# A change to a kernel

A Trainium2 kernel in raw Bass. Each change is traced through the code before it is run; then its result is given, and at the end why.

## The inputs

From the reference program:

~~~python
D_MODEL = 1024
BATCH = 1
SEQ = 512
DEPTH = 1
CTX_LEN = 256
GRID_W = 64
D_MIX = D_MODEL
HEAD_DIM = 64
ATT_HEADS = 8
ATT_KV_HEADS = 2
GQA_GROUP = ATT_HEADS // ATT_KV_HEADS
D_ATT = ATT_HEADS * HEAD_DIM
D_ATT_KV = ATT_KV_HEADS * HEAD_DIM
ATT_SCALE = HEAD_DIM ** -0.5
ROPE_THETA = 10000.0
ROPE_PAIRS = HEAD_DIM // 4
Q_BLOCK = 128
RWKV_HEADS = 8
RWKV_HEAD = 64
D_RWKV = RWKV_HEADS * RWKV_HEAD
D_DECAY_LORA = 64
D_AAA_LORA = 64
D_GATE_LORA = 128
D_RWKV_IN = 3 * D_RWKV + D_DECAY_LORA + D_AAA_LORA + D_GATE_LORA
D_IN = D_ATT + 2 * D_ATT_KV + D_RWKV_IN
ATT_CUTS = (D_ATT, D_ATT + D_ATT_KV, D_ATT + 2 * D_ATT_KV)
RWKV_CUTS = (D_RWKV, 2 * D_RWKV, 3 * D_RWKV, 3 * D_RWKV + D_DECAY_LORA,
             3 * D_RWKV + D_DECAY_LORA + D_AAA_LORA)
N_EXPERTS = 16
CAPACITY_FACTOR = 2
D_EXPERT = D_MODEL
N_MOD = 6
LN_EPS = 1e-5
RMS_EPS = 1e-6
GN_EPS = 64e-5
L2_EPS = 1e-12
ALPHA = (2.0 * DEPTH) ** 0.25
BETA = (8.0 * DEPTH) ** -0.25
DEPTH_2 = 2
N_HEADS_DIL = 6
def setup_inputs(seed=0):
    out = dict(first_inputs(seed))
    for name, value in second_inputs(seed + 1).items():
        if name != "x":
            out[name + "_2"] = value
    return out
def setup_inputs(seed=0):
    import zlib
    import numpy as np
    out = dict(_drawn_inputs(seed))
    spreads = {}
    factors = {'q_gain': 8.0,
     'k_gain': 8.0,
     'decay_up': 8.0,
     'lnx_g': 4.031,
     'lnx_b': 8.0,
     'diff_subln_gain_2': 4.851}
    for name, (base, spread) in spreads.items():
        noise = np.random.default_rng([zlib.crc32(name.encode()), seed]).standard_normal(out[name].shape)
        drawn = base * np.exp(spread * noise) if base else spread * noise
        out[name] = __import__('jax').numpy.asarray(drawn.astype(out[name].dtype))
    for name, factor in factors.items():
        out[name] = (out[name] * factor).astype(out[name].dtype)
    return out
~~~

## The kernel

This version passes the check below. Parts that the changes do not touch are left out, as marked.

~~~python
from contextlib import ExitStack
import math
import numpy as np
# ... lines 4 to 9 stand in the diff
P = 128
D = 1024
KD = D // P
T, TC = 512, 256
NT, NTC = T // P, TC // P
NTA = NT + NTC
NALL = T + TC
HD = 64
NH, NKV = 8, 2
NE, CAP = 16, 64
NRW = 14
FF = 2816
NF = FF // P
# ... lines 23 to 25 left out
SLOT = 4096
RING = 4
NEG = -1.0e30
def constants():
    t = np.arange(P)
    ident = np.eye(P, dtype=np.float32)
    cum = np.zeros((2, P, 258), np.float32)
# ... lines 33 to 35 left out
    first = (s <= mid) * 1.0
    cum[0, :, 0:128] = (s <= q) * 1.0 - first
# ... lines 38 to 60 left out
    before = np.zeros((P, NT, T), np.float32)
# ... lines 62 to 66 left out
    mult = np.zeros(rel.shape)
# ... lines 68 to 76 left out
    return {"k_ident": ident, "k_cum": cum, "k_gram": gram, "k_lev": lev, "k_ones2": ones2,
            "k_hsel": hsel, "k_rope": rope, "k_before": before, "k_slots": slots,
            "k_bias": np.ascontiguousarray(bias), "k_sb": np.ascontiguousarray(sb)}
class Marks:
    def __init__(self, known, final):
        self.known, self.now, self.final, self.sems = known, {}, final, {}
    def past(self, *key):
        lane, n = self.known.get(key, ("pe", 0))
        assert not self.final or key in self.known, key
        return self.sems[lane], n
class Lane:
    def __init__(self, name, engine, sem, marks):
        self.name, self.engine, self.sem, self.marks = name, engine, sem, marks
        self.wait_ge = engine.wait_ge
        self.n = 0
    def did(self, ins, *key):
        self.n += 1
        if key:
            self.marks.now[key] = (self.name, self.n)
    def name_last(self, *key):
        self.marks.now[key] = (self.name, self.n)
    def own(self):
        return self.sem, self.n
def build(nc, a, out, known, final, upto, debug):
    ctx = ExitStack()
    marks = Marks(known, final)
    with ctx:
# ... lines 104 to 120 stand in the diff
            def take(self, *shape):
                r = region(self.at, *shape)
                self.at += int(np.prod(shape))
                assert self.at <= self.end, ("arena", self.at, self.end)
                return r
            def branch(self):
                return Stack(self.at, self.end)
        lanes = {}
        for name, eng in (("pe", nc.tensor), ("act", nc.scalar), ("dve", nc.vector), ("pool", nc.gpsimd),
                          ("sp", nc.sync)):
# ... lines 131 to 134 left out
        ring_full = [sem(f"ring_full{i}") for i in range(RING)]
# ... lines 136 to 138 left out
        past = marks.past
        V, S, TE, G = nc.vector, nc.scalar, nc.tensor, nc.gpsimd
        views = {"final_x": None}
        def program(l_):
            me = l_
            n_loads, smalls, stages = [0], {}, []
            slot_fills = [0] * RING
            keep = Stack(RING * SLOT)
            def stream_many(parts):
                n = n_loads[0]
                n_loads[0] += 1
                at, views_ = (n % RING) * SLOT, []
                if me.name == "sp" and n >= RING:
                    me.wait_ge(*past("freed", n - RING))
                for shape, src in parts:
                    views_.append(region(at, *shape))
                    at += int(np.prod(shape))
                    if me.name == "sp":
                        me.engine.dma_start(views_[-1], src).then_inc(ring_full[n % RING], 16)
                slot_fills[n % RING] += 16 * len(parts)
                return (n, slot_fills[n % RING]), views_
            def stream(src, shape):
                n, v = stream_many([(shape, src)])
                return n, v[0]
            def hold_stream(after):
                if me.name == "sp":
                    for e in ("pe", "act", "dve", "pool"):
                        me.wait_ge(*past("end", after, e))
            def small(key, pairs, after=None):
                smalls[key] = (small_in[len(smalls)], 16 * len(pairs))
                if me.name == "sp":
                    if after:
                        for e in ("pe", "act", "dve", "pool"):
                            me.wait_ge(*past("end", after, e))
                    for dst, src in pairs:
                        me.engine.dma_start(dst, src).then_inc(smalls[key][0], 16)
            def stage(name, **fns):
                if me.name == "sp":
                    stages.append(name)
                    return
                fn = fns.get(me.name)
                if fn is not None:
                    if stages:
                        for other in ("pe", "act", "dve", "pool"):
                            me.wait_ge(*past("end", stages[-1], other))
# ... lines 184 to 190 stand in the diff
                            l.wait_ge(*past(name, "read", i - 8))
                        for n in g.get("loads", ()):
                            l.wait_ge(ring_full[n[0] % RING], n[1])
                        for k in g.get("have", ()):
# ... lines 195 to 200 stand in the diff
                            if m[0] == "t":
                                ins = TE.transpose(m[1](bank), m[2], m[3])
                            else:
                                ins = TE.matmul(m[1](bank), m[2], m[3], start=m[4], stop=m[5])
# ... lines 205 to 215 stand in the diff
                            if g["by"] == who:
                                l.wait_ge(*past(name, "made", i))
                                g["read"](l, banks[:, i % 8, :])
                                l.name_last(name, "read", i)
                        extra = act_extra if who == "act" else dve_extra
                        if extra:
                            extra(l)
                    return f
                stage(name, pe=f_pe, act=reader("act"), dve=reader("dve"), pool=pool_fn)
            def copy_out(dst, view=lambda b: b):
                def read(l, bank):
                    if l is act:
                        l.did(S.activation(dst, view(bank), ACT.Copy).then_inc(l.sem, 1))
                    else:
                        l.did(V.tensor_copy(dst, view(bank)).then_inc(l.sem, 1))
                return read
            def acc(view, pairs):
                n = len(pairs)
                return [("m", view, x, y, i == 0, i == n - 1) for i, (x, y) in enumerate(pairs)]
            def halves(i):
# ... lines 236 to 241 stand in the diff
            gt2 = keep.take(D)
            modcol = keep.take(48, 2)
            stats = keep.take(256)
            base = keep.branch()
            m = base.branch()
            c16, sil, sg16 = m.take(P), m.take(16), m.take(16)
            modrow, brow = m.take(6 * D), m.take(6 * D)
            small("mod", [(c16[0:8, :], a["c"].rearrange("o (k p) -> (o k) p", p=P)),
                          (c16[8:16, :], a["c_ctx"].rearrange("(k p) -> k p", p=P)),
                          (brow[0:1, :], a["b_ada"]), (brow[1:2, :], a["b_ada"])])
            def silu_c_read(l, bank):
                l.did(S.activation(sg16, bank[:, 0:16], ACT.Sigmoid).then_inc(l.sem, 1), "silu_c")
            def silu_c(l):
                l.wait_ge(*past("silu_c"))
                l.did(V.tensor_tensor(sil, banks[:, 0, 0:16], sg16, ALU.mult).then_inc(l.sem, 1))
            def fill_ones(l):
                l.did(G.memset(ones, 1.0).then_inc(l.sem, 1))
            products("c_T", [{"have": ("mod", "const"), "by": "act", "read": silu_c_read,
                              "mms": [("t", lambda b: b[:, 0:16], c16[0:16, :], ident[0:16, 0:16])]}],
                     dve_extra=silu_c, pool_fn=fill_ones)
            silv = sil.rearrange("p (v k) -> p k v", k=KD)
            w_ada = a["w_ada"][0].rearrange("(k p) n -> p k n", p=P)
            groups = []
            for n in range(12):
                ln, w = stream(w_ada[:, :, n * 512:(n + 1) * 512], (KD, 512))
                cs = slice(n * 512, (n + 1) * 512)
                def read(l, bank, cs=cs):
                    l.did(V.tensor_tensor(modrow[0:2, cs], bank[0:2, :], brow[0:2, cs], ALU.add).then_inc(l.sem, 1))
# ... lines 270 to 277 left out
            groups = [{"by": "dve", "read": modcol_read,
# ... lines 279 to 285 left out
            def norm_stage(name, src, dst, tiles, need, affine=None, into=None):
# ... lines 287 to 290 left out
                def f_dve(l):
# ... lines 292 to 304 left out
                    for i in range(tiles):
                        l.did(V.tensor_scalar(dst(i), src(i), mv[:, i, 0:1], rs[:, i:i + 1], ALU.subtract, ALU.mult).then_inc(l.sem, 1))
# ... lines 307 to 320 left out
            def transpose_groups(src, dst_of, n_tiles, tile0, nk, col=None, width=P):
                gs = []
                for k in range(nk):
                    def read(l, bank, k=k):
                        v = bank[:, 0:n_tiles * P]
                        if col is None:
                            if l is act:
                                l.did(S.activation(dst_of(k), v, ACT.Copy).then_inc(l.sem, 1))
# ... lines 329 to 341 left out
            hT = m.take(KD, NALL)
# ... lines 343 to 353 left out
            hT = m.take(KD, NALL)
# ... lines 355 to 379 left out
            products("cols", [{"have": ("cols",), "by": "dve", "read": cols_read,
                               "mms": [("t", lambda b: b[:, 0:34], rows[0:34, :], ident[0:34, 0:34])]}],
                     pool_fn=pad_zero)
            w_in = a["w_in"][0].rearrange("(k p) n -> p k n", p=P)
            ws = [stream(w_in[:, :, s * 512:(s + 1) * 512], (KD, 512)) for s in range(5)]
            groups = []
# ... lines 386 to 395 left out
            for j in range(NRW):
# ... lines 397 to 399 left out
                for t0, t1, o in ((0, T, 1), (T, NALL, 3)):
                    def read(l, bank, j=j, t0=t0, t1=t1, o=o):
                        if j >= 2 and t0 == 0:
                            l.wait_ge(*past("shifted", j - 2))
                        l.did(S.activation(pb[:, j % 2, t0 + o:t1 + o], bank[:, 0:t1 - t0], ACT.Copy).then_inc(l.sem, 1),
# ... lines 405 to 422 left out
            def attention(name, heads, width, score, val, dst, scale, bufs, bias=None, lam=None, need=()):
                units = [(i, h, t) for i, h in enumerate(heads) for t in range(NT)]
# ... lines 425 to 444 left out
                def f_pe(l):
                    for k in need:
                        l.wait_ge(*smalls[k])
                    def turn(u):
                        i, h, t = units[u]
                        l.wait_ge(*past(name, "P", u))
                        for g in range((n_key[t] + 3) // 4):
                            b, c = tb_of[u, g]
                            if c >= 3:
                                l.wait_ge(*past(name, "T", *by_cnt[c - 3]))
                            for j in range(4 * g, min(4 * g + 4, n_key[t])):
                                ins = TE.transpose(banks[:, b, (j - 4 * g) * P:(j - 4 * g + 1) * P],
                                                   sb(u)[:, j * P:(j + 1) * P], ident)
                            l.did(ins.then_inc(l.sem, 1), name, "turned", u, g)
                        if t == NT - 1:
                            if i >= 1:
                                l.wait_ge(*past(name, "out", i - 1))
                            for g in range((n_key[t] + 3) // 4):
                                l.wait_ge(*past(name, "T", u, g))
                            po = HD * (h % 2)
                            for j in range(n_key[t]):
                                q0 = 0 if full else j * P
                                ins = TE.matmul(banks[po:po + HD, 7, q0:T], val(h, j), pt[:, i % 2, j, q0:T],
                                                start=(j == 0), stop=(j == n_key[t] - 1))
                            l.did(ins.then_inc(l.sem, 1), name, "pv", i)
                    ahead = 3 if nset == 1 and not full else 2
                    for u in range(len(units) + lag):
                        if u < len(units):
                            i, h, t = units[u]
                            if u >= ahead:
                                l.wait_ge(*past(name, "E", u - ahead))
                            for s, pieces in enumerate(score(h, t)):
                                w = width(t)
                                for q, k, c, n in pieces:
                                    ins = TE.matmul(sc_view(u, s, w)[:, c:c + n], q, k, start=True, stop=True)
                            l.did(ins.then_inc(l.sem, 1), name, "S", u)
                        if u >= lag:
                            turn(u - lag)
                def f_dve(l):
# ... lines 484 to 497 left out
                                                         op0=ALU.mult, op1=ALU.add).then_inc(l.sem, 1), name, "P", u)
                        else:
                            l.did(V.tensor_scalar(p1, p1, c[:, 4:5], None, ALU.mult).then_inc(l.sem, 1), name, "P", u)
                    for u in range(len(units) + 1):
                        if u < len(units):
# ... lines 503 to 506 left out
                            if u >= 3:
                                l.wait_ge(*past(name, "turned", u - 3, (n_key[units[u - 3][2]] + 3) // 4 - 1))
# ... lines 509 to 522 left out
                def f_act(l):
                    def evac(u):
                        i, h, t = units[u]
                        for g in range((n_key[t] + 3) // 4):
# ... lines 527 to 529 left out
                            m_ = min(4, n_key[t] - 4 * g)
                            l.did(S.activation(pt[:, i % 2, 4 * g:4 * g + m_, t * P:(t + 1) * P],
                                               banks[:, tb_of[u, g][0], 0:m_ * P].rearrange("p (a b) -> p a b", b=P),
                                               ACT.Copy).then_inc(l.sem, 1), name, "T", u, g)
                        if t == NT - 1:
                            l.wait_ge(*past(name, "pv", i))
                            po = HD * (h % 2)
                            l.did(S.activation(dst(h), banks[po:po + HD, 7, :], ACT.Copy).then_inc(l.sem, 1), name, "out", i)
# ... lines 538 to 552 left out
            def part_two():
# ... lines 554 to 573 left out
                def qk_dve(l):
# ... lines 575 to 600 left out
                    for t in range(NT):
# ... lines 602 to 604 left out
                        cs = tab[:, 0].unsqueeze(1).to_broadcast([P, 10, 2, 16])
# ... lines 606 to 650 left out
            def part_three():
# ... lines 652 to 671 left out
                XT = high.take(CELLS, 2, 256)
# ... lines 673 to 743 left out
                def step(n):
# ... lines 745 to 846 left out
                    def lev_pe(l):
                        def second(i, q):
# ... lines 849 to 853 left out
                            for h in range(2):
# ... lines 855 to 857 left out
                                if i < 6:
                                    ins = TE.matmul(b[:, h * 256 + P:h * 256 + 256], p1, tt, start=True, stop=True)
                            l.did(ins.then_inc(l.sem, 1), lv, "XTmade", i, q)
                        for i in range(1, 7):
                            for q in range(CELLS):
# ... lines 863 to 869 left out
                                for h in range(2):
                                    ins = TE.matmul(b[:, h * P:(h + 1) * P], Al(q)[:, h * P:(h + 1) * P], XT[:, q, h, 0:P],
                                                    start=True, stop=True)
                                l.did(ins.then_inc(l.sem, 1), lv, "P1made", i, q)
# ... lines 874 to 877 left out
                    def lev_act(l):
                        for i in range(1, 7):
                            for q in range(CELLS):
# ... lines 881 to 883 left out
                                l.did(S.activation(P1(q), banks[:, ((i - 1) * CELLS + q) % 4, 0:256], ACT.Copy).then_inc(l.sem, 1), lv, "P1", i, q)
# ... lines 885 to 894 left out
                    def seq_pe(l):
                        for d in range(2):
                            if n:
                                l.wait_ge(*past(sq_, "state", d))
                            for q in range(4 * d, 4 * d + 4):
# ... lines 900 to 902 left out
                                for h in range(2):
                                    ins = TE.matmul(banks[:, d, hd(q, h)], Gm[:, q, h, 256:384], vtm[:, order[d][n], hd(q, h)],
                                                    start=(n == 0), stop=(n == 0 or h == 1))
                            l.did(ins.then_inc(l.sem, 1), sq_, "Wmade", d)
                        for d in range(2):
                            l.wait_ge(*past(sq_, "W", d))
                            for q in range(4 * d, 4 * d + 4):
                                for h in range(2):
                                    ins = TE.matmul(banks[:, 2 + d, hd(q, h)], XT[:, q, h, 0:P], wu[:, 0, d, hd(q, h)],
                                                    start=True, stop=True)
                            l.did(ins.then_inc(l.sem, 1), sq_, "Umade", d)
                        for d in range(2):
                            l.wait_ge(*past(sq_, "U", d))
                            c = order[d][n]
                            if n < NTA - 1:
                                for q in range(4 * d, 4 * d + 4):
                                    js = slice((q % 4) * P, (q % 4 + 1) * P)
                                    TE.matmul(banks[:, 4 + d, js], BKt[:, q, 0, :], wu[:, 1, d, js], start=True, stop=False)
                                    ins = TE.matmul(banks[:, 4 + d, js], BKt[:, q, 1, :], vtm[:, c, js], start=False, stop=True)
                                l.did(ins.then_inc(l.sem, 1), sq_, "Smade", d)
                            if c < NT:
                                for q in range(4 * d, 4 * d + 4):
                                    TE.matmul(banks[:, 6 + d, (q % 4) * P:(q % 4 + 1) * P], RA[:, q, P:256], state[:, d, q % 4, :],
                                              start=True, stop=False)
                                    for h in range(2):
                                        TE.matmul(banks[:, 6 + d, hd(q, h)], Gm[:, q, h, 128:256], wu[:, 1, d, hd(q, h)],
                                                  start=False, stop=False)
                                        ins = TE.matmul(banks[:, 6 + d, hd(q, h)], Gm[:, q, h, 384:512], vtm[:, c, hd(q, h)],
                                                        start=False, stop=(h == 1))
                                l.did(ins.then_inc(l.sem, 1), sq_, "Ymade", d)
                    def seq_act(l):
                        for d in range(2):
                            l.wait_ge(*past(sq_, "Wmade", d))
                            l.did(S.activation(wu[:, 0, d, :], banks[:, d, :], ACT.Copy).then_inc(l.sem, 1), sq_, "W", d)
                        for d in range(2):
                            l.wait_ge(*past(sq_, "Umade", d))
                            l.did(S.activation(wu[:, 1, d, :], banks[:, 2 + d, :], ACT.Copy).then_inc(l.sem, 1), sq_, "U", d)
                    def seq_dve(l):
# ... lines 941 to 950 left out
                        for d in range(2):
# ... lines 952 to 964 left out
                            if c < NT:
                                l.wait_ge(*past(sq_, "Ymade", d))
                                first = order[1 - d].index(c) > n
                                if first:
                                    l.did(V.tensor_copy(ytm[:, c, :], banks[:, 6 + d, :]).then_inc(l.sem, 1))
                                else:
                                    l.did(V.tensor_tensor(ytm[:, c, :], banks[:, 6 + d, :], ytm[:, c, :], ALU.add).then_inc(l.sem, 1))
# ... lines 972 to 989 left out
                small("lnx", [(lg, a["lnx_g"].to_broadcast([P, 512])), (lb, a["lnx_b"].to_broadcast([P, 512]))],
                      after="rwkv5seq")
# ... lines 992 to 994 left out
                def gn_dve(l):
# ... lines 996 to 1000 left out
                    l.did(V.tensor_tensor(y3, y3, bc(mu8), ALU.subtract).then_inc(l.sem, 1))
# ... lines 1002 to 1026 left out
            def part_four():
                x1 = region(base.at, NT, D)
                xin_at, gt_at, y_at, hid_at = (base.at + n * D for n in (4, 12, 16, 24))
# ... lines 1030 to 1032 left out
                small("ln1", [(xr, a["x"][0].rearrange("(t p) n -> p t n", p=P)),
                              (g1, a["ln1_g"].to_broadcast([P, D])), (b1, a["ln1_b"].to_broadcast([P, D]))],
                      after="rwkv5seq")
# ... lines 1036 to 1069 left out
                before = sm.take(P)
# ... lines 1071 to 1074 left out
                def logits_read(l, bank):
# ... lines 1076 to 1078 left out
                    l.did(V.tensor_tensor(aff, lg, mx4.unsqueeze(2).to_broadcast([P, NT, NE]), ALU.subtract).then_inc(l.sem, 1), "router_in")
# ... lines 1080 to 1089 left out
                products("router", [{"have": ("router",), "by": "dve", "read": logits_read, "mms": [
# ... lines 1091 to 1093 left out
                    act_extra=router_act, dve_extra=router_dve)
# ... lines 1095 to 1102 left out
                def ranks(l):
                    l.engine.wait_ge(scratch_io, 32)
                    for t in range(NT):
                        for e in range(NE):
                            s_ = aff[:, t, e:e + 1]
# ... lines 1108 to 1162 left out
                hid = hb.take(2, D)
                sgt = hb.take(2, 512)
                hidT = hb.take(2, KD, P)
# ... lines 1166 to 1173 left out
                def gate_up(q):
                    for hf in range(2):
                        v = slice(hf * 512, hf * 512 + 512)
                        for kind in ("gate", "up"):
# ... lines 1178 to 1180 left out
                            if kind == "gate":
                                def first(l, bank, q=q, hf=hf):
                                    if 2 * q + hf >= 2:
                                        l.wait_ge(*past(ex_, "gated", 2 * q + hf - 2))
                                    l.did(S.activation(sgt[:, hf, :], bank, ACT.Sigmoid).then_inc(l.sem, 1), ex_, "sig", q, hf)
                                def read(l, bank, q=q, hf=hf, v=v):
                                    l.wait_ge(*past(ex_, "sig", q, hf))
                                    if q >= 2:
                                        l.wait_ge(*past(ex_, "turned", q - 2))
                                    l.did(V.tensor_tensor(hid[:, q % 2, v], bank, sgt[:, hf, :], ALU.mult).then_inc(l.sem, 1), ex_, "gated", 2 * q + hf)
                                g["first"] = ("act", first)
                            else:
                                def read(l, bank, q=q, hf=hf, v=v):
                                    l.wait_ge(*l.own())
                                    l.did(V.tensor_tensor(hid[:, q % 2, v], bank, hid[:, q % 2, v], ALU.mult).then_inc(l.sem, 1), ex_, "hid", q, hf)
                            g["read"] = read
                            gs.append(g)
                def down(q):
                    for hf in range(2):
# ... lines 1200 to 1202 left out
                        def read(l, bank, q=q, hf=hf):
                            if q >= 2:
                                l.wait_ge(*past(ex_, "downed", q - 2))
                            l.did(S.activation(hidT[:, q % 2, 4 * hf:4 * hf + 4, :], bank.rearrange("p (a b) -> p a b", b=P),
                                               ACT.Copy).then_inc(l.sem, 1), ex_, "hidT", q, hf)
# ... lines 1208 to 1210 left out
                        gs.append(g)
                    for hf in range(2):
                        v = slice(hf * 512, hf * 512 + 512)
                        w = pair_weights("down", q, hf)
                        g = {"by": halves(hf), "loads": [w[0][0], w[1][0]], "after": [(ex_, "hidT", q, 0), (ex_, "hidT", q, 1)],
                             "mms": two(w, lambda k, e, q=q: hidT[:, q % 2, k, 64 * e:64 * e + 64]),
                             "read": copy_out(ysb[:, q, v])}
                        if hf == 1:
                            g["name"] = (ex_, "downed", q)
                        gs.append(g)
                for q in range(NE // 2 + 1):
                    if q < NE // 2:
                        gate_up(q)
                    if q:
                        down(q - 1)
                products(ex_, gs)
                small("ln2", [(region(xin_at, D), a["ln2_g"].to_broadcast([P, D])),
                              (region(xin_at + D, D), a["ln2_b"].to_broadcast([P, D]))], after="experts")
                tmpx2 = region(xin_at + 2 * D, 2, 512)
                residual("scatter", None, gt2, x1, x1,
                         lambda q, t, hf: (GgT[:, q, t * P:(t + 1) * P], ysb[:, q, hf * 512:(hf + 1) * 512]), NE // 2, tmpx2, hv="ln2")
                norm_stage("norm_x2", lambda i: x1[:, i, :], lambda i: x1[:, i, :], NT, [],
                           affine=(region(xin_at, D), region(xin_at + D, D)))
# ... lines 1234 to 1240 stand in the diff
                ones2 = rest.take(P)
                sbk = rest.take(3, P)
                lamp = rest.take(2, 4, 32)
                lam = rest.take(8)
                st = rest.take(3, 8)
                ss = rest.take(16)
                grows = region(base.at + 4 * D, P)
                gains = a["norm_gains_2"]
                small("second", [(grows[0:96, :], gains.rearrange("l n (k p) -> (l n k) p", p=P)),
                                 (grows[96:98, 0:64], a["diff_subln_gain_2"]), (grows[96:98, 64:128], a["diff_subln_gain_2"]),
                                 (ones2, a["k_ones2"]), (sbk, a["k_sb"]),
                                 (lamp, a["diff_lambda_2"].rearrange("l a n -> (l a n)").unsqueeze(0).to_broadcast([P, 256]))],
                      after="norm_x2")
                lam_init = [0.8 - 0.6 * math.exp(-0.3 * l) for l in range(2)]
                def lam_dve(l):
# ... lines 1256 to 1261 left out
                    l.did(V.tensor_tensor(lam[:, 4:6], lv[:, :, 1], lv[:, :, 0], ALU.subtract).then_inc(l.sem, 1))
# ... lines 1263 to 1271 left out
                def between(name, coef, row, col, key=None):
                    ybank = lambda t: banks[:, 2 * t:2 * t + 2, :].rearrange("p a b -> p (a b)")
                    scr = region(rest_end, 2, D)
                    def f_act(l):
# ... lines 1276 to 1292 left out
                        for t in range(NT):
                            for hf in (1,):
                                l.wait_ge(*past(name, "turned", t, hf))
                                for i in range(4):
                                    k = 4 * hf + i
                                    if True:
                                        l.did(S.activation(hT[:, k, t * P:(t + 1) * P], banks[:, 2 * t + hf, i * P:(i + 1) * P],
                                                           ACT.Copy, scale=col(k)).then_inc(l.sem, 1))
# ... lines 1301 to 1333 left out
                    def evac(l, t):
                        for hf in (0,):
                            l.wait_ge(*past(name, "turned", t, hf))
                            for i in range(4):
                                k = 4 * hf + i
                                if True:
                                    l.did(V.tensor_scalar(hT[:, k, t * P:(t + 1) * P], banks[:, 2 * t + hf, i * P:(i + 1) * P],
                                                          col(k), None, ALU.mult).then_inc(l.sem, 1))
                    def f_pe(l):
                        if col is None:
                            return
                        for t in range(NT):
                            l.wait_ge(*past(name, "xs", t))
                            for hf in range(2):
                                for i in range(4):
                                    k = 4 * hf + i
# ... lines 1350 to 1355 stand in the diff
                body = rest.at
# ... lines 1357 to 1403 stand in the diff
                    qk = m5.take(16, T)
                    y_at_ = rest_end - 2 * D
                    odd_a = [region(y_at_ + 3 * 512, T), grow[:, 0:T], grow[:, T:2 * T]]
                    qz_a = lambda h: qk[:, h // 2, :] if h % 2 == 0 else odd_a[h // 2]
                    vt = m5.take(NT, D)
                    extra = m5.at
                    w_src = a["w_in_2"][l_].rearrange("(k p) n -> p k n", p=P)
                    ws = [stream(w_src[:, :, s_ * 512:(s_ + 1) * 512], (KD, 512)) for s_ in range(6)]
                    fm = {c * P: i for i, c in enumerate([0, 1, 2, 3, 4, 5, 9, 10, 11, 12, 15, 16, 17, 18, 19, 20])}
                    tm = {768: (256, 0), 1024: (128, 256), 1664: (256, 384), 2688: (384, 640)}
                    gs = []
                    for c0 in sorted(list(fm) + list(tm)):
                        n, w = ws[c0 // 512]
                        o = c0 % 512
                        if c0 in fm:
                            i = fm[c0]
                            def read(l, bank, i=i):
                                if 10 <= i < 13:
                                    if l is act:
                                        l.did(S.activation(qk[:, i, :], bank, ACT.Copy, scale=HD ** -0.5).then_inc(l.sem, 1))
                                    else:
                                        l.did(V.tensor_scalar(qk[:, i, :], bank, HD ** -0.5, None, ALU.mult).then_inc(l.sem, 1))
                                elif i < 3:
                                    for h in range(2):
                                        hs = slice(64 * h, 64 * h + 64)
# ... lines 1429 to 1458 left out
                    def pad_b_pool(l):
                        l.did(G.memset(region(body, 6 * T), 0.0).then_inc(l.sem, 1))
# ... lines 1461 to 1497 left out
                    products(nm + "sub", [{"by": "dve", "read": (lambda l, b, i=i: sub_read(l, b, i)),
                                           "mms": acc(lambda b: b, [(ones2, sq2[:, i, :])])} for i in range(2)],
                             act_extra=sub_act, dve_extra=sub_dve)
# ... lines 1501 to 1514 left out
                    def st_pe(l):
                        def zs(i, b0, start_only):
                            for s_ in (0, 1, 3, 2):
                                b, c, _ = where[s_]
                                n = T - s_ * P
                                ins = TE.matmul(banks[:, b0 + b, c:c + n], qk[:, 13 + i // 2, s_ * P:(s_ + 1) * P],
                                                qz_c(i)[:, s_ * P:T], start=True, stop=start_only)
                                if not start_only:
                                    for j in range(s_, NT):
                                        m_ = T - j * P
                                        oj = where[j][2]
                                        ins = TE.matmul(banks[:, b0 + b, c + (j - s_) * P:c + n], sbk[:, 0 if j == s_ else 1, :],
                                                        sp[:, i % 2, oj:oj + m_], start=False, stop=(j == NT - 1))
                            return ins
                        for i in range(6 + 2):
# ... lines 1530 to 1533 left out
                            if i >= 2:
# ... lines 1535 to 1539 left out
                                for j in range(NT):
                                    oj = where[j][2]
                                    ins = TE.matmul(banks[po:po + HD, 6 + h % 2, j * P:T], vt[:, j, 640 + h * HD:640 + (h + 1) * HD],
                                                    wt[:, h % 2, oj:oj + T - j * P], start=(j == 0), stop=(j == NT - 1))
                                l.did(ins.then_inc(l.sem, 1), nb, "pv", h)
# ... lines 1545 to 1572 left out
                    def out_copy(l, h):
                        po = half(h)
                        l.did(S.activation(mixT[po:po + HD, 5 + h // 2, :], banks[po:po + HD, 6 + h % 2, :], ACT.Copy).then_inc(l.sem, 1), nb, "o", h)
# ... lines 1576 to 1607 left out
                    def out_pe(l):
                        for hf, (n, w) in enumerate(wos):
                            l.wait_ge(ring_full[n[0] % RING], n[1])
                            for t in range(NT):
                                for k in range(KD):
                                    ins = TE.matmul(banks[:, 2 * t + hf, :], mixT[:, k, t * P:(t + 1) * P], w[:, k, :],
                                                    start=(k == 0), stop=(k == KD - 1))
                            l.did(ins.then_inc(l.sem, 1), nm, "out", hf)
# ... lines 1616 to 1637 left out
            if me.name == "sp":
# ... lines 1639 to 1643 left out
                for name in debug or ():
                    v = views[name]
                    shape = [v.shape[i] for i in range(len(v.shape))]
                    sends.append((nc.dram_tensor("dbg_" + name, shape, F32, kind="ExternalOutput").ap(), v))
# ... lines 1648 to 1652 left out
        def _(eng):
            program(lanes["sp"])
        @block.tensor
        def _(eng):
            program(pe)
        @block.scalar
        def _(eng):
            program(act)
        @block.vector
        def _(eng):
            program(dve)
        @block.gpsimd
        def _(eng):
# ... lines 1666 to 1692 left out
~~~

## The check

Each version is built for the chip and then run in the instruction-level simulator with its race detector on. The run must end, and the outputs must be finite and agree with the reference within bounds. A version can fail by a data race, a semaphore race, a deadlock, NaN or inf, wrong values, a read of memory that it has not written, or a refusal by the build. The simulator fills memory that was never written with NaN and refuses most reads of bytes that still belong to an earlier tile.

## Change 1, to the kernel above

~~~diff
--- before.py
+++ after.py
@@ -4,6 +4,7 @@
 import concourse.bass as bass
 from concourse import mybir
 F32 = mybir.dt.float32
+F32R = mybir.dt.float32r
 ALU = mybir.AluOpType
 ACT = mybir.ActivationFunctionType
 AX = mybir.AxisListType
@@ -104,17 +105,31 @@
         def sem(name):
             return ctx.enter_context(nc.semaphore(name))
         ARENA = 52992
-        arena = ctx.enter_context(nc.sbuf_tensor("arena", [P, ARENA], F32))
+        RING_WORDS = RING * SLOT
+        arena_at = (nc.sbuf_base + 31) // 32 * 32
+        ring = ctx.enter_context(nc.sbuf_tensor("ring", [P, RING_WORDS], F32))
+        arena = ctx.enter_context(nc.sbuf_tensor("arena", [P, ARENA - RING_WORDS], F32))
+        def parts_of(name, off, words):
+            t = nc.alloc_sbuf_tensor_at(name, [P, words], F32R, offset=arena_at + 4 * off)
+            def view(at, *shape):
+                assert off <= at and at + int(np.prod(shape)) <= off + words
+                return shaped(t[:, at - off:at - off + int(np.prod(shape))], shape)
+            return view
         banks = ctx.enter_context(nc.psum_tensor("banks", [P, 8, 512], F32))
         used = [0]
-        def region(off, *shape):
-            n = int(np.prod(shape))
-            assert off + n <= ARENA, (off, shape)
-            ap = arena[:, off:off + n]
+        def shaped(ap, shape):
             if len(shape) > 1:
                 names = " ".join("abcde"[:len(shape)])
                 ap = ap.rearrange(f"p ({names}) -> p {names}", **{k: v for k, v in zip("abcde", shape)})
             return ap
+        def region(off, *shape):
+            n = int(np.prod(shape))
+            if off < RING_WORDS:
+                assert off + n <= RING_WORDS, (off, shape)
+                return shaped(ring[:, off:off + n], shape)
+            assert off + n <= ARENA, (off, shape)
+            return shaped(arena[:, off - RING_WORDS:off - RING_WORDS + n], shape)
+        ring_r = parts_of("ring_r", 0, RING_WORDS)
         class Stack:
             def __init__(self, at, end=ARENA):
                 self.at, self.end = at, end
@@ -184,7 +199,27 @@
                     fn(me)
                 me.name_last("end", name, me.name)
                 stages.append(name)
-            def products(name, groups, act_extra=None, dve_extra=None, pool_fn=None):
+            def split(l, name, v, unit, depth):
+                x_, lo, hi, n = unit
+                if l is act:
+                    if n is not None:
+                        l.wait_ge(ring_full[n[0] % RING], n[1])
+                    if v >= depth:
+                        l.wait_ge(*past(name, "used", v - depth))
+                    l.did(S.activation(hi, x_, ACT.Copy).then_inc(l.sem, 1), name, "hi", v)
+                else:
+                    l.wait_ge(*past(name, "hi", v))
+                    l.did(V.tensor_tensor(lo, x_, hi, ALU.subtract).then_inc(l.sem, 1), name, "lo", v)
+            def three(view, parts, start=True, stop=True):
+                ms = []
+                for (xh_, xl_), (yh_, yl_) in parts:
+                    ms += [(xh_, yh_), (xh_, yl_), (xl_, yh_)]
+                return [("m", view, x_, y_, start and i == 0, stop and i == len(ms) - 1) for i, (x_, y_) in enumerate(ms)]
+            def products(name, groups, act_extra=None, dve_extra=None, pool_fn=None, units=(), depth=2, before=None):
+                def split_ahead(l, g, done):
+                    while done[0] < min(len(units), g.get("unit", -depth) + depth):
+                        split(l, name, done[0], units[done[0]], depth)
+                        done[0] += 1
                 def f_pe(l):
                     for i, g in enumerate(groups):
                         if i >= 8:
@@ -195,6 +230,8 @@
                             l.wait_ge(*smalls[k])
                         for key in g.get("after", ()):
                             l.wait_ge(*past(*key))
+                        if "unit" in g:
+                            l.wait_ge(*past(name, "lo", g["unit"]))
                         bank = banks[:, i % 8, :]
                         ms = g["mms"]
                         for j, m in enumerate(ms):
@@ -205,11 +242,17 @@
                         l.did(ins.then_inc(l.sem, 1), name, "made", i)
                         if "name" in g:
                             l.name_last(*g["name"])
+                        if "unit" in g:
+                            l.name_last(name, "used", g["unit"])
                         for n in g.get("loads", ()):
                             l.name_last("freed", n[0])
                 def reader(who):
                     def f(l):
+                        done = [0]
+                        if before:
+                            before(l)
                         for i, g in enumerate(groups):
+                            split_ahead(l, g, done)
                             if g.get("first", (None,))[0] == who:
                                 l.wait_ge(*past(name, "made", i))
                                 g["first"][1](l, banks[:, i % 8, :])
@@ -236,6 +279,7 @@
                 return "act" if i % 2 else "dve"
             ident = keep.take(P)
             ones = keep.take(P)
+            mixT_at = keep.at
             mixT = keep.take(8, T)
             small("const", [(ident, a["k_ident"])])
             gt1 = keep.take(D)
@@ -1234,7 +1278,8 @@
                 views.update(x2=x1)
             def part_five():
                 x = region(base.at, NT, D)
-                hT = region(base.at + 4 * D, KD, T)
+                hT_at = base.at + 4 * D
+                hT = region(hT_at, KD, T)
                 rest = Stack(base.at + 8 * D)
                 gcols = rest.take(98)
                 grow = rest.take(D)
@@ -1350,6 +1395,9 @@
                                     ins = TE.transpose(banks[:, 2 * t + hf, i * P:(i + 1) * P], ytmp[:, t % 2, k * P:(k + 1) * P], ident)
                                 l.did(ins.then_inc(l.sem, 1), name, "turned", t, hf)
                     stage(name, act=f_act, dve=f_dve, pe=f_pe)
+                ytmp_at = rest.at
+                ffn_r = parts_of("ffn_r", ytmp_at, ARENA - ytmp_at)
+                mix_r, h_r = parts_of("mix_r", mixT_at, KD * T), parts_of("h_r", hT_at, KD * T)
                 ytmp = rest.take(2, D)
                 rest_end = rest.at
                 rest.take(2, D)
@@ -1357,47 +1405,87 @@
                 gcol = lambda l, n: (lambda k: gcols[:, (l * 6 + n) * KD + k:(l * 6 + n) * KD + k + 1])
                 def ffn(l_, f_):
                     nm = f"ffn{l_}{f_}"
-                    hidT = region(body, NF, T)
-                    sgt = region(rest_end, 2, T)
+                    free = Stack(ytmp_at)
+                    hid_at = free.at
+                    hid = free.take(NF, T)
+                    hid_lo = ffn_r(hid_at, NF, T)
+                    DEPTH = 3
+                    hi_at = free.at
+                    free.take(DEPTH, 2048)
+                    his = [ffn_r(hi_at + i * 2048, 2048) for i in range(DEPTH)]
+                    hid_hi_at = free.at
+                    free.take(2, 2, T)
+                    hid_his = [ffn_r(hid_hi_at + i * 2 * T, 2, T) for i in range(2)]
+                    hT_hi, hT_lo = mix_r(mixT_at, KD, T), h_r(hT_at, KD, T)
                     wg, wu, wd = (a["w_ffn_" + n + "_2"][l_, f_] for n in ("gate", "up", "down"))
                     src = lambda w, c: w.rearrange("(k p) n -> p k n", p=P)[:, :, c * 256:(c + 1) * 256]
-                    gs = []
+                    def split_h(l):
+                        for i in range(4):
+                            ks = slice(2 * i, 2 * i + 2)
+                            split(l, nm + "h", i, (hT[:, ks, :], hT_lo[:, ks, :], hT_hi[:, ks, :], None), 4)
+                    gs, units = [], []
                     for s_ in range(NF // 2):
                         n, w = stream_many([((KD, 256), src(wg, s_)), ((KD, 256), src(wu, s_))])
+                        at_ = (n[0] % RING) * SLOT
                         for c in range(2):
                             f = 2 * s_ + c
-                            cs = slice(c * P, (c + 1) * P)
+                            cut = lambda ap, c=c: ap.rearrange("p (k c n) -> p k c n", k=16, c=2)[:, :, c, :]
+                            hi = his[f % DEPTH].rearrange("p (k n) -> p k n", n=P)
+                            lo = cut(ring_r(at_, SLOT))
+                            units.append((cut(region(at_, SLOT)), lo, hi, n))
                             def first(l, bank, f=f):
-                                if f >= 2:
-                                    l.wait_ge(*past(nm, "gated", f - 2))
-                                l.did(S.activation(sgt[:, f % 2, :], bank, ACT.Sigmoid).then_inc(l.sem, 1), nm, "sig", f)
+                                l.did(S.activation(hid[:, f, :], bank, ACT.Sigmoid).then_inc(l.sem, 1), nm, "sig", f)
                             def read(l, bank, f=f):
                                 l.wait_ge(*past(nm, "sig", f))
-                                l.did(V.tensor_tensor(hidT[:, f, :], bank, sgt[:, f % 2, :], ALU.mult).then_inc(l.sem, 1), nm, "gated", f)
+                                l.did(V.tensor_tensor(hid[:, f, :], bank, hid[:, f, :], ALU.mult).then_inc(l.sem, 1))
                             def read_up(l, bank, f=f):
                                 l.wait_ge(*l.own())
-                                l.did(V.tensor_tensor(hidT[:, f, :], bank, hidT[:, f, :], ALU.mult).then_inc(l.sem, 1), nm, "hid", f)
-                            gs.append({"by": "dve", "first": ("act", first), "read": read, "loads": [n],
-                                       "mms": acc(lambda b: b, [(w[0][:, k, cs], hT[:, k, :]) for k in range(KD)])})
-                            gs.append({"by": "dve", "read": read_up, "loads": [n],
-                                       "mms": acc(lambda b: b, [(w[1][:, k, cs], hT[:, k, :]) for k in range(KD)])})
-                    products(nm, gs)
-                    downs = []
+                                l.did(V.tensor_tensor(hid[:, f, :], bank, hid[:, f, :], ALU.mult).then_inc(l.sem, 1))
+                            for j in range(2):
+                                gs.append({"by": "dve", "read": read_up if j else read, "loads": [n], "unit": f,
+                                           "after": [(nm + "h", "lo", 3)] if not gs else [],
+                                           "mms": three(lambda b: b, [((hi[:, 8 * j + k, :], lo[:, 8 * j + k, :]),
+                                                                       (hT_hi[:, k, :], hT_lo[:, k, :])) for k in range(KD)])})
+                                if j == 0:
+                                    gs[-1]["first"] = ("act", first)
+                    products(nm, gs, units=units, depth=DEPTH, before=split_h)
+                    dn, pairs = nm + "down", NF // 2
+                    downs, w_units, h_units = [], [], []
                     for s_ in range((NF + 3) // 4):
                         m_ = min(4, NF - 4 * s_)
-                        downs.append(stream(wd.rearrange("(f p) n -> p f n", p=P)[:, 4 * s_:4 * s_ + m_, :], (m_, D)) + (m_,))
+                        downs.append(stream(wd.rearrange("(f p) n -> p f n", p=P)[:, 4 * s_:4 * s_ + m_, :], (m_, D)))
+                    for u in range(pairs):
+                        n, _ = downs[u // 2]
+                        at_ = (n[0] % RING) * SLOT + (u % 2) * 2 * D
+                        w_units.append((region(at_, 2, D), ring_r(at_, 2, D),
+                                        his[u % DEPTH].rearrange("p (f n) -> p f n", n=D), n))
+                        fs = slice(2 * u, 2 * u + 2)
+                        h_units.append((hid[:, fs, :], hid_lo[:, fs, :], hid_his[u % 2], None))
                     small(nm + "g", [(grow, gains[l_, 1 if f_ == 0 else 5, :].unsqueeze(0).to_broadcast([P, D]))], after=nm)
-                    def f_pe(l):
-                        for s_, (n, w, m_) in enumerate(downs):
-                            l.wait_ge(ring_full[n[0] % RING], n[1])
-                            for f in range(4 * s_, 4 * s_ + m_):
+                    def split_down(l):
+                        for u in range(pairs):
+                            split(l, dn + "h", u, h_units[u], 2)
+                            split(l, dn, u, w_units[u], DEPTH)
+                    def down_pe(l):
+                        for u in range(pairs):
+                            l.wait_ge(*past(dn, "lo", u))
+                            _, w_lo, w_hi, n = w_units[u]
+                            for c in range(2):
+                                f = 2 * u + c
                                 for t in range(NT):
+                                    ts = slice(t * P, (t + 1) * P)
                                     for hf in range(2):
-                                        ins = TE.matmul(banks[:, 2 * t + hf, :], hidT[:, f, t * P:(t + 1) * P],
-                                                        w[:, f - 4 * s_, hf * 512:(hf + 1) * 512], start=(f == 0), stop=(f == NF - 1))
-                            l.did(ins.then_inc(l.sem, 1), nm, "downed", s_)
-                            l.name_last("freed", n[0])
-                    stage(nm + "down", pe=f_pe)
+                                        ns = slice(hf * 512, (hf + 1) * 512)
+                                        h_hi, h_lo = hid_his[u % 2][:, c, ts], hid_lo[:, f, ts]
+                                        bank = banks[:, 2 * t + hf, :]
+                                        TE.matmul(bank, h_hi, w_hi[:, c, ns], start=(f == 0), stop=False)
+                                        TE.matmul(bank, h_hi, w_lo[:, c, ns], start=False, stop=False)
+                                        ins = TE.matmul(bank, h_lo, w_hi[:, c, ns], start=False, stop=(f == NF - 1))
+                            l.did(ins.then_inc(l.sem, 1), dn, "used", u)
+                            l.name_last(dn + "h", "used", u)
+                            if u % 2 or u == pairs - 1:
+                                l.name_last("freed", n[0])
+                    stage(dn, pe=down_pe, act=split_down, dve=split_down)
                 def mixer(l_):
                     nm = f"mix{l_}"
                     m5 = Stack(body)
~~~

### Trace

1. Inventory.
- `F32R` is a new dtype name.
- The old arena becomes `ring` (16384 words) plus `arena` (36608 words). `parts_of` lays F32R tensors over them by address, `region` picks a tensor by offset, and `ring_r` covers the ring.
- `split` and `three` are new. `products` gains `units`, `depth` and `before`, a PE wait on "lo" and a "used" mark.
- `mixT_at` and `hT_at` record offsets. `ffn_r`, `mix_r` and `h_r` are F32R views.
- `ffn` is rewritten: `hid`, three `his`, two `hid_his`, and a down stage that uses PE, ACT and DVE over all eight banks.

2. Do the two base tensors still cover all old offsets? Ring slots start at 0, 4096, 8192 and 12288, and the largest part ends at 16384, so none crosses. `keep` starts at `RING * SLOT` = 16384, the first word of `arena`. The F32R offset is `arena_at + 4 * off`. The ring holds 65536 bytes, a multiple of 32, so `arena` follows directly if allocation is consecutive. The total remains 52992 words, or 211968 bytes, as before.

3. Space in `ffn`, where the margin looks small. `keep` takes 128+128+4096+1024+1024+96+256 = 6752, so `base.at` = 23136. `rest` starts at 23136+8192 = 31328. It then takes 98+1024+128+384+256+8+24+16 = 1938, giving `ytmp_at` = 33266. `free` takes 22*512 = 11264, 3*2048 = 6144 and 2*1024 = 2048, in all 19456. The end is 52722 words against 52992, which leaves 1080 bytes. Some lines between are left out, and a take there could change this; the printed ones fit.

4. Does `hid` at 33266 clobber something live? It covers `ytmp`, `scr` at `rest_end` and the old body. Those belong to `between` and `mixer`, which are other stages. Each stage begins with `me.wait_ge(*past("end", stages[-1], other))` for all four engines. `grow`, loaded by `small(nm + "g")` during the down stage, lies below 33266. The overlap is separated in time.

5. `hT_hi` goes to `mixT`, and `hT_lo` overwrites `hT` in place. The residual uses `x`, a separate region, and the next `between` that is given a `col` writes `hT` again. `mixT` is printed as the mixer's output. Its unprinted writers cannot be checked for something kept across stages, but nothing printed keeps a value there through an FFN.

6. Head split. ACT writes hi for i = 0..3, with v < 4 so no "used" wait. DVE waits "hi", then writes lo over x. ACT has finished reading x by then. PE's first group has `"after": [(nm + "h", "lo", 3)]`; that count on DVE covers lo 0 to 3, and each of those waited for its hi. Later groups follow on the same PE queue.

7. Weight layout. Gate is (8,256) at slot offset 0 and up is (8,256) at 2048. `cut` views 4096 words as k=16, c=2, n=128, so k 0..7 are gate and 8..15 are up. `hi` is 2048 = 16*128. The index `8 * j + k` with j=0 pairs with sigmoid and `read`, and j=1 with `read_up`. The right matrices meet.

8. Running the loop. At group 0, unit 0: done goes 0 to 3, splitting units 0, 1 and 2 into `his[0..2]`. ACT waits `ring_full`, whose value is 32 more for the two parts; it is the full total, so partial DMA counts cannot satisfy it. At group 2, unit 1: split 3 writes `his[0]` after "used" 0, which is group 1 made. Group 1 needs only lo 0, so it can finish. Middle, group 20, unit 10: split 12 waits "used" 9, made by group 19. Last, unit 21: the bound is min(22, 24) = 22, so nothing extra is split.

9. Can ACT, DVE and PE form a cycle? PE group 20 waits for read 12 on DVE. DVE reached read 12 (unit 6) after splitting unit 8, whose hi needs "used" 5, group 11. Every dependence goes back to a smaller group, so there is no cycle.

10. Is a slot refilled while ACT or DVE still uses it? SP waits "freed", renamed by the last group on that load, f = 2s+1 up. PE waited `past(name, "lo", g["unit"])` for both units of the slot, DVE waited for hi, and ACT waited for the DMA. The refill therefore follows all readers and the in-place lo writer.

11. `hid` writes: ACT puts the sigmoid in `hid[:, f, :]`, and DVE waits "sig" and multiplies in place. `read_up` waits `l.own()`, which the Trainium skill's Vector engine page calls for, since its DRAIN does not make a same-engine read after write safe. The gate bank is read by ACT and then DVE with "sig" between, so they do not collide, and bank reuse waits "read" i-8.

12. Down stage: pairs = 11, with six loads of 4,4,4,4,4,2 rows. u=0 uses load 0 offset 0, u=1 offset 2048, and u=10 load 5 offset 0 with 2048 words, exactly what was loaded. Hid hi waits used u-2 for two buffers; weight hi waits used u-3 for three. Both marks are set after PE's last matmul of u. PE waits (dn,"lo",u), which comes after the hid lo on DVE, so one count covers both. "freed" comes at u = 1, 3, 5, 7, 9 and 10. Down loads 4 and 5 wait for u=1 and u=3, and SP's later `small` waits only for stage nm. That runs through.

13. Accumulation: for each bank, start is set only at f=0 on the hi*hi matmul, and stop on f=21's last. Each group owns a whole bank, so no start clears another's bits. `three` does likewise.

14. Operands: every matmul pairs F32R with F32R, with 512 moving columns into one bank. Each F32R byte is written through an F32R output of ACT or DVE first; DMAs write only through F32 tensors such as `ring`. hi+lo with three products loses only lo*lo, so the values stay close if F32R rounds on write. If it did not, lo would be zero and precision would fall to one pass. The Trainium skill does not say which.

15. One open point: `parts_of("ffn_r", ...)`, `mix_r` and `h_r` sit inside `program`, which every lane runs, so each name is allocated five times at the same offset. Whether the builder accepts repeated names and overlapping placement is not shown. The addresses agree, so behaviour would be right if accepted.

16. Weighing: no race, cycle or wrong index was found. The riskiest new access is DVE's in-place lo over the ring slot against SP's refill, closed by `l.wait_ge(*past(name, "lo", g["unit"]))` ahead of "freed". What remains is a build refusal over repeated allocations, with precision behind it. The forecast is a pass.

Verdict before the run: it passes the check (chance of passing: 75 in 100).

### Result

The version was refused by the build.

~~~text
AssertionError: SBUF tensor ffn_r_376 offset=149576 not aligned to 32
  line 1742, in _: program(lanes["sp"])
  line 1725, in program: part_five()
  line 1399, in part_five: ffn_r = parts_of("ffn_r", ytmp_at, ARENA - ytmp_at)
  line 113, in parts_of: t = nc.alloc_sbuf_tensor_at(name, [P, words], F32R, offset=arena_at + 4 * off)
~~~

## Trying a fix

The build asks every tensor that `alloc_sbuf_tensor_at` places, called as it is here, to start at a multiple of 32 bytes. `ffn_r` was given 149576, which is 4674 * 32 + 8. Its word offset `ytmp_at` is 33266: `base.at` 23136, plus 8192, plus the 1938 words taken from `rest`. Then 4 * 33266 = 133064, so `arena_at` is 16512, a multiple of 32; the 8 stray bytes are the 2 words by which 33266 exceeds 33264. The new `parts_of` line passes that raw offset on. `ring_r` at 0, `mix_r` at 16640 and `h_r` at 27232 are multiples of 8 words. One repair is to place the tensor on a multiple of 8 words, and it is best to keep every view's address. Rounding down inside `parts_of` does so and leaves the mixer's partly unprinted layout unmoved; padding `rest` would shift it.

~~~diff
--- before.py
+++ after.py
@@ -111,8 +111,9 @@
         arena = ctx.enter_context(nc.sbuf_tensor("arena", [P, ARENA - RING_WORDS], F32))
         def parts_of(name, off, words):
-            t = nc.alloc_sbuf_tensor_at(name, [P, words], F32R, offset=arena_at + 4 * off)
+            start = off // 8 * 8
+            t = nc.alloc_sbuf_tensor_at(name, [P, off + words - start], F32R, offset=arena_at + 4 * start)
             def view(at, *shape):
                 assert off <= at and at + int(np.prod(shape)) <= off + words
-                return shaped(t[:, at - off:at - off + int(np.prod(shape))], shape)
+                return shaped(t[:, at - start:at - start + int(np.prod(shape))], shape)
             return view
         banks = ctx.enter_context(nc.psum_tensor("banks", [P, 8, 512], F32))
~~~

`ffn_r` now starts at word 33264, byte 149568, and spans 19728 words to the unchanged end at 52992. Views still begin at 33266 or later, because their assertion tests the old `off`, so the two extra words are never accessed. The other three tensors keep their offsets. The suffix in `ffn_r_376` suggests that repeated names are made distinct. What remains is a fault that the refusal hid, in F32R operand rules or precision; the synchronisation traced without a gap. Chance of passing: 82 in 100.

The patched version read memory that it had not written, or went out of bounds.

~~~text
RuntimeError: Attempt to read data for sbuf tensor mix_r_23340 (id: 19) accessed memory that's potentially conflicting with
  - mix_r_18575 (line 114, 
~~~

### A second try, on top of the first

The alignment refusal is gone: the version builds, and a second fault that it hid now shows. The simulator refuses a read through `mix_r_23340` because its bytes are held by `mix_r_18575`; the message is cut there. These are two tensors at one address. Every engine runs `program`, so each call of `parts_of` in `part_five` makes a new tensor per lane. In `split`, ACT writes `hi` through its own `mix_r`, and DVE then reads that operand through another; likely these are the two named. PE would meet the same with `mix_r`, `h_r`, `ffn_r`. Step 15 saw the repeated allocation, but wrongly took equal addresses as enough. All lanes must share one tensor per name, as they share `ring_r`. Keeping the tensors by name in `parts_of` mends all three at once.

~~~diff
--- before.py
+++ after.py
@@ -110,7 +110,10 @@
         ring = ctx.enter_context(nc.sbuf_tensor("ring", [P, RING_WORDS], F32))
         arena = ctx.enter_context(nc.sbuf_tensor("arena", [P, ARENA - RING_WORDS], F32))
+        made = {}
         def parts_of(name, off, words):
             start = off // 8 * 8
-            t = nc.alloc_sbuf_tensor_at(name, [P, off + words - start], F32R, offset=arena_at + 4 * start)
+            if name not in made:
+                made[name] = nc.alloc_sbuf_tensor_at(name, [P, off + words - start], F32R, offset=arena_at + 4 * start)
+            t = made[name]
             def view(at, *shape):
                 assert off <= at and at + int(np.prod(shape)) <= off + words
~~~

Each name has one offset and size in every lane, so the first lane's tensor serves all, and what ACT or DVE writes is read by PE through the same tensor. `made` is new for each `build`. The risk is the remaining aliasing: the F32 `ring` is read at `c=1` after `ring_r` took the interleaved `c=0` bytes, which passes only if ownership is kept per byte. Unprinted reads of `mixT` or a precision shortfall weigh less. A pass is more likely than not. Chance of passing: 72 in 100.

The patched version passed the check.

The run confirms both hunks together, the rounded start and one shared tensor per name; the patched version was not run on a chip. The patch removes the build's refusal and the ownership conflict, adds no wait and gives up nothing of the change. Neither hunk moves a view or changes an instruction's order, so the engines are told to touch the same bytes as in change 1. The hunks satisfy the builder's placement rule and the simulator's bookkeeping of which tensor holds a byte; they do not change what the kernel computes. The first try's "the two extra words are never accessed" holds only for access through `ffn_r`: they are the last two words of `ss = rest.take(16)`, which `arena` still serves. The second try's "passes only if ownership is kept per byte" asks too much: the `c=0` and `c=1` parts alternate in runs of 128 words, so the pass shows only that ownership is kept finely enough to tell those 512-byte runs apart.

## Why change 1 failed

The placement rule comes from the build's message: a tensor placed by `alloc_sbuf_tensor_at`, called as it is here, starts at a multiple of 32 bytes. It is a rule of the builder's, on top of the element alignment that the Trainium skill's SBUF page asks of operands. Before the change, `ytmp` was a slice of the one `arena` tensor, so its start was never a tensor's offset.

The second rule comes from the simulator: it refuses most reads through one placed tensor of bytes last written through another at the same address. Before the change, all lanes used the same tensor, made once outside `program`. The first patch left one twin per lane, at equal addresses, so the order of the engines was not at fault. The second patch gives writer and reader the same tensor.

On a chip. The build refuses this version, so no program exists and nothing reaches a chip.

The trace in hindsight. Step 3 had the deciding number, `ytmp_at` = 33266, and used it only for the space sum. Step 2 noted that the ring's 65536 bytes are a multiple of 32 but did not put the other offsets into the F32R formula. The rounding of `arena_at` was the printed hint. Dividing each offset passed to `parts_of` by 8 words would have shown the remainder of 2. It comes from `gcols = rest.take(98)`, since every other printed take in that sum is a multiple of 8.

Step 15 found the repeated allocation and asked whether the builder would accept it. Once the offset was rounded, the builder did, and the simulator refused the read. Its sentence "The addresses agree, so behaviour would be right if accepted" was wrong for this check, which tells twins apart even at one address. `ring_r` was the contrast: it is made once, outside `program`. Step 16 therefore weighed the repeats only as a build refusal and missed alignment altogether.

The count in step 3 stands: 270 words, or 1080 bytes, are left, and the patched version keeps them, since it moves no view.

To carry over. When a change turns slices of one large tensor into tensors placed by `alloc_sbuf_tensor_at`, reduce every offset passed to it modulo 32 bytes, summing the takes before it, with odd-sized ones such as `take(98)` included. Then check that what is read through such a tensor was written through that same tensor, whichever lane wrote it. A tensor that several lanes share must therefore be allocated once, not once per call of `program`.
